# A change to a kernel

A Trainium2 kernel in Tile. Each change is traced through the code before it is run; then its result is given, and at the end why.

## The inputs

From the reference program:

~~~python
D_MODEL = 2048
BATCH = 1
SEQ = 256
DEPTH = 4
GRID_W = 64
CTX_LEN = 256
N_MIXERS = 3
D_BRANCH = D_MODEL
NORM_EPS = 1e-6
FOURIER_GROUPS = 8
HEAD_DIM = 64
N_HEADS = D_BRANCH // HEAD_DIM
N_KV_HEADS = 4
GQA_GROUP = N_HEADS // N_KV_HEADS
WINDOW = 128
BLOCK = 128
BAND = 3 * BLOCK
ROPE_BASE = 10000.0
ATTN_SCALE = HEAD_DIM ** -0.5
NEG_INF = -1e30
ATTN_IN = (N_HEADS + 2 * N_KV_HEADS) * HEAD_DIM + D_BRANCH
CONV_WIDTH = 31
N_FOURIER_LAYERS = (DEPTH + 2) // 3
N_ATTN_LAYERS = (DEPTH + 1) // 3
N_CONV_LAYERS = DEPTH // 3
kernel_name = 'hybrid_fourier_window_conformer_dit'
_drawn_inputs = setup_inputs
def setup_inputs(seed: int = 0) -> dict:
    key = jax.random.key(seed)
    ks = jax.random.split(key, 20)
    f32 = jnp.float32
    def nrm(k, shape, s):
        return jax.random.normal(k, shape, f32) * s
    d, e = D_MODEL, D_BRANCH
    return {
        'x': nrm(ks[0], (BATCH, SEQ, d), 1.0),
        'c': nrm(ks[1], (BATCH, d), 1.0),
        'ctx': nrm(ks[2], (BATCH, CTX_LEN, d), 1.0),
        'c_ctx': nrm(ks[3], (d,), 1.0),
        'norm_g': 1.0 + nrm(ks[4], (DEPTH, d), 0.05),
        'ada_w': nrm(ks[5], (DEPTH, d, 3 * d), 0.5 * d ** -0.5),
        'ada_b': nrm(ks[6], (DEPTH, 3 * d), 0.02),
        'four_w_in': nrm(ks[7], (N_FOURIER_LAYERS, d, 2 * e), d ** -0.5),
        'four_w_out': nrm(ks[8], (N_FOURIER_LAYERS, e, d), e ** -0.5),
        'attn_w_in': nrm(ks[9], (N_ATTN_LAYERS, d, ATTN_IN), d ** -0.5),
        'attn_sink': nrm(ks[10], (N_ATTN_LAYERS, N_HEADS), 0.5),
        'attn_w_out': nrm(ks[11], (N_ATTN_LAYERS, e, d), e ** -0.5),
        'conv_w_in': nrm(ks[12], (N_CONV_LAYERS, d, 3 * e), d ** -0.5),
        'conv_dw_w': nrm(ks[13], (N_CONV_LAYERS, CONV_WIDTH, e), CONV_WIDTH ** -0.5),
        'conv_dw_b': nrm(ks[14], (N_CONV_LAYERS, e), 0.02),
        'conv_ln_g': 1.0 + nrm(ks[15], (N_CONV_LAYERS, e), 0.05),
        'conv_ln_b': nrm(ks[16], (N_CONV_LAYERS, e), 0.02),
        'conv_w_out': nrm(ks[17], (N_CONV_LAYERS, e, d), e ** -0.5),
        'final_g': 1.0 + nrm(ks[18], (d,), 0.05),
    }
def setup_inputs(seed=0):
    import zlib
    import numpy as np
    out = dict(_drawn_inputs(seed))
    spreads = {}
    factors = {'ctx': 4.026,
     'norm_g': 3.09,
     'ada_b': 2.86,
     'attn_sink': 64.0,
     'conv_dw_b': 8.0,
     'conv_ln_g': 7.604,
     'conv_ln_b': 25.312}
    for name, (base, spread) in spreads.items():
        noise = np.random.default_rng([zlib.crc32(name.encode()), seed]).standard_normal(out[name].shape)
        drawn = base * np.exp(spread * noise) if base else spread * noise
        out[name] = __import__('jax').numpy.asarray(drawn.astype(out[name].dtype))
    for name, factor in factors.items():
        out[name] = (out[name] * factor).astype(out[name].dtype)
    return out
~~~

## The kernel

This version passes the check below. Parts that the changes do not touch are left out, as marked.

~~~python
import math
from contextlib import ExitStack
import numpy as np
import concourse.bass as bass
import concourse.tile as tile
from concourse import mybir
from concourse.masks import make_identity
from concourse._compat import with_exitstack
F32 = mybir.dt.float32
F32R = mybir.dt.float32r
BF16 = mybir.dt.bfloat16
AF = mybir.ActivationFunctionType
ALU = mybir.AluOpType
AX = mybir.AxisListType
PSUM = bass.MemoryType.PSUM
P = 128
D = 2048
KT = D // P
EPS = 1e-6
TAPS = 31
# ... lines 21 to 30 stand in the diff
SV = 26
SV1 = 28
SV2 = 22
LASTK = 1
WI = 5
OWN = 1
BS = 3
BS3 = 0
JZ = 8
A0Z = 2
PB1 = 0
# ... lines 42 to 49 stand in the diff
RP = 300
RP2 = 0
FH = 300
FJ = 3
FK = 0
NS1 = 2
TZ = 3
AWB = 4
RB = 4
# ... lines 59 to 64 stand in the diff
               conv_dw_b, conv_ln_g, conv_ln_b, conv_w_out, final_g, dft, rope, maskc, out):
    nc = tc.nc
    mm = nc.tensor.matmul
    cp = ctx.enter_context(tc.tile_pool(name="cp", bufs=1))
    wp = ctx.enter_context(tc.tile_pool(name="wp", bufs=1))
    ps_rs = ctx.enter_context(tc.tile_pool(name="ps_rs", bufs=1, space=PSUM))
    def rs_bank(n="rsb"):
        return ps_rs.tile([P, 512], F32, tag="rs", name=nm(n))
    def pool(st, name, space=None):
        kw = {} if space is None else {"space": space}
        return st.enter_context(tc.tile_pool(name=name, bufs=1, reuse_waits="tile", **kw))
    uid = [0]
    def nm(s):
        uid[0] += 1
        return f"{s}_{uid[0]}"
    def tmp(shape=(P, 512), dt=F32):
        return wp.tile(list(shape), dt, tag="tmp", bufs=TB, name=nm("tmp"))
    ident = cp.tile([P, P], F32, name="ident")
    make_identity(nc, ident)
    ones = cp.tile([P, P], F32, name="ones")
    nc.vector.memset(ones[:], 1.0)
    eps_t = cp.tile([P, 1], F32, name="eps_t")
    nc.vector.memset(eps_t[:], EPS)
    sel = cp.tile([P, 2], F32, name="sel")
    for o in range(2):
        nc.vector.tensor_reduce(sel[:, o:o + 1], ident[:, o:o + 97:32], axis=AX.X, op=ALU.add)
# ... lines 91 to 101 stand in the diff
    colT = cp.tile([P, 64], F32, name="colT")
    modc = [cp.tile([P, 48, 2 if l < 2 else 1], F32, name=f"modc{l}") for l in range(4)]
    def rows_T(dst, srcs, q=nc.scalar):
        n = sum(s.shape[0] for s in srcs)
        t = tmp((P, P))
        o = 0
        for s in srcs:
            q.dma_start(t[o:o + s.shape[0], :], s)
            o += s.shape[0]
        pt = rs_bank("rt")
        nc.tensor.transpose(pt[:, :n], t[:n, :], ident[:n, :n])
        if dst is not None:
            nc.vector.tensor_copy(dst, pt[:, :n])
        return pt
    def w_rows(w, k0, c0, n=2):
        return w[k0 * P:(k0 + n) * P, c0:c0 + 512].rearrange("(k p) c -> p k c", p=P)
    def w_pairs(w, g, c0):
        return w[g * 256:(g + 1) * 256, c0:c0 + 512].rearrange("(p e) c -> p e c", e=2)
    wbox = [None, None, 0, None, 0]
    every = [0, 0]
    def w_piece(src, deint=False, lo_eng=None, n=2, prio=SPLIT_PRIO):
        pl, nb = wbox[0], 2
        if wbox[3] is not None:
            wbox[4] += 1
            if wbox[4] % 3 == 1:
                pl, nb = wbox[3], 1
        raw = pl.tile([P, 2, 512], F32, tag="raw", bufs=nb, name=nm("raw"))
        if isinstance(src, list):
            for b, v in enumerate(src):
                nc.sync.dma_start(raw[:, :, b * 256:(b + 1) * 256], v)
        else:
            nc.sync.dma_start(raw[:, 0:n, :], src)
        pl, nb = wbox[0], 2
        if wbox[1] is not None:
            wbox[2] += 1
            if wbox[2] % 3 == 1:
                pl, nb = wbox[1], 1
        hi = pl.tile([P, 2, 512], F32R, tag="whi", bufs=nb, name=nm("whi"))
        lo = pl.tile([P, 2, 512], F32R, tag="wlo", bufs=nb, name=nm("wlo"))
        if deint:
            iv = raw[:, 0:n, :].rearrange("p k (g i e) -> p (k g) i e", g=2, e=2)
            hv = hi[:, 0:n, :].rearrange("p k (g e i) -> p (k g) i e", g=2, e=2)
            lv = lo[:, 0:n, :].rearrange("p k (g e i) -> p (k g) i e", g=2, e=2)
        else:
            iv, hv, lv = raw[:], hi[:], lo[:]
        eng = lo_eng or nc.vector
        if every[0] and lo_eng is None:
            every[1] += 1
            if every[1] % every[0] == 0:
                eng = nc.gpsimd
        with tc.high_priority(offset=prio):
            parts = n if eng is nc.vector else 1
            h = iv.shape[1] // parts
            for a in range(parts):
                c = slice(a * h, (a + 1) * h)
                nc.scalar.copy(hv[:, c], iv[:, c])
                eng.tensor_sub(lv[:, c], iv[:, c], hv[:, c].bitcast(F32))
        return hi, lo
    def gemm_T(outs, piece, rhs, kts, pump=None, span=(0, KT), n=2):
        for i, kt in enumerate(kts):
            whi, wlo = piece(kt)
            for ci, (o, first) in enumerate(outs):
                for k in range(n):
                    hh, hl = rhs(kt + k)
                    a, b = whi[:, k, ci * P:(ci + 1) * P], wlo[:, k, ci * P:(ci + 1) * P]
                    st = first and kt + k == span[0]
                    mm(o, a, hh, start=st, stop=False, skip_group_check=True)
                    mm(o, a, hl, start=False, stop=False, skip_group_check=True)
                    mm(o, b, hh, start=False, stop=kt + k == span[1] - 1, skip_group_check=True)
            if pump:
                pump()
    def outs4(banks):
        return [(b[:], True) for b in banks]
    def outs2(banks):
        return [(b[:, 256 * h:256 * h + 256], h == 0) for b in banks for h in range(2)]
    def gemm_N(accs, piece, lhs, kts, pump=None):
        for i, kt in enumerate(kts):
            whi, wlo = piece(kt)
            for m, acc in enumerate(accs):
                for k in range(2):
                    hh, hl = lhs(kt + k, m)
                    st = kt + k == 0
                    mm(acc[:], hh, whi[:, k, :], start=st, stop=False)
                    mm(acc[:], hh, wlo[:, k, :], start=False, stop=False)
                    mm(acc[:], hl, whi[:, k, :], start=False, stop=kt + k == KT - 1)
            if pump:
                pump()
    def ada_tiles(k, n, j, pl, pa):
        w = 2 * P * n
        for q in range(4):
            if j == 0 and q > 1:
                aw = wp.tile([P, D // 2], F32, tag="aw", bufs=AWB, name=nm("aw"))[:].rearrange("p (k c) -> p k c", k=4)
            else:
                aw = pl.tile([P, 4, 512], F32, tag="aw", bufs=2, name=nm("aw"))
            for i in range(2):
                c0 = (1 - i) * D + P * k
                nc.sync.dma_start(aw[:, :, i * P * n:(i + 1) * P * n],
                                  ada_w[0, q * 512:(q + 1) * 512, c0:c0 + P * n].rearrange("(k p) c -> p k c", p=P))
            for g in range(4):
                cs = csil[:, 4 * q + g, :] if q else csil0[:, g, :]
                mm(pa[32 * g:32 * g + cs.shape[-1], :w], cs, aw[:, g, :w],
# ... lines 203 to 205 left out
        with tc.high_priority(offset=FH if j < FJ else 0):
            a = tmp()
            nc.scalar.copy(a[:, :w], pa[:, :w])
            for i in range(2 * n):
                mm(pa[:, 2 * i:2 * i + 2], a[:, i * P:(i + 1) * P], sel[:], start=True, stop=True)
            for i, c0 in enumerate((16 + k, k)):
                dst = modc[0][:, c0:c0 + n, :]
                nc.vector.tensor_add(dst, pa[:, 2 * n * i:2 * n * (i + 1)].rearrange("p (k o) -> p k o", o=2),
                                     adabT[:, c0:c0 + n].unsqueeze(2).to_broadcast([P, n, 2]))
                if i == 0:
                    nc.vector.scalar_tensor_tensor(dst, dst, 1.0, ngT[:, k:k + n].unsqueeze(2).to_broadcast([P, n, 2]),
                                                   op0=ALU.add, op1=ALU.mult)
        yield
    def ada_group(l, s, st):
        pa = acc = None
        for kt in range(KT):
            aw = st.get(l, s, kt)
            if st.pe:
                fp = pa is None
# ... lines 225 to 232 stand in the diff
            else:
                cc = csil[:, kt, 0:1]
                fd = acc is None
                if fd:
                    acc = cp.tile([P, D], F32, tag="adacc", name=nm("adacc"))
                w = D // 2
                for i in range(2):
                    cs = slice(w * i, w * i + w)
                    if fd:
                        ins = nc.vector.tensor_scalar(acc[:, cs], aw[i][:], cc, None, op0=ALU.mult)
                    else:
                        ins = nc.vector.scalar_tensor_tensor(acc[:, cs], aw[i][:], cc, acc[:, cs],
                                                             op0=ALU.mult, op1=ALU.add)
                    if ada_v.behind is not None:
                        tc.add_manual_dep(ins.ins, ada_v.behind.ins.name,
                                          mybir.DependencyInfo(mybir.DependencyClass.NoSync, mybir.DependencyReason.DATA),
                                          reason="the start of a layer goes first")
                        ada_v.behind = None
            yield
        no = 2 if acc is None else 1
        if acc is not None:
            fp = pa is None
# ... lines 255 to 261 stand in the diff
        for j in range(4):
            mm(pa[:, 8 * j:8 * j + 8], a[:, j * P:(j + 1) * P], sel8[:], start=True, stop=True, skip_group_check=True)
        no = min(no, 2 if l < 2 else 1)
        dst = modc[l][:, 16 * s:16 * s + 16, 0:no]
        c0 = 48 * l + 16 * s
        for o in range(no):
            dv = modc[l][:, 16 * s:16 * s + 16, o].rearrange("p (g j) -> p g j", g=4)
            nc.vector.tensor_add(dv, pa[:, :32].rearrange("p (j g o) -> p g j o", g=4, o=2)[:, :, :, o],
                                 adabT[:, c0:c0 + 16].rearrange("p (g j) -> p g j", g=4))
        if s == 1:
            g = ngT[:, 16 * l:16 * l + 16].unsqueeze(2).to_broadcast([P, 16, no])
            nc.vector.scalar_tensor_tensor(dst, dst, 1.0, g, op0=ALU.add, op1=ALU.mult)
        yield
    psa_box = [None]
    class Stream:
# ... lines 277 to 280 left out
        def get(self, l, s, kt):
            aw = []
            for h in range(2):
                t = wp.tile([P, D // 2], F32, tag="aw", bufs=AWB, name=nm("aw"))
                c0 = s * D + h * (D // 2)
                nc.sync.dma_start(t[:], ada_w[l, kt * P:(kt + 1) * P, c0:c0 + D // 2])
# ... lines 287 to 291 left out
        def pump(self, k):
# ... lines 293 to 303 left out
        def plan(self, quarters, steps):
            self.rate = max(0.0, (4 * quarters - self.done) / steps)
            self.goal = 4 * quarters
        def step(self):
            if self.done < self.goal:
                self.pump(self.rate)
            elif self.open:
                self.close()
        def until(self, l, s):
            need = KT * (self.todo.index((l, s)) + 1)
            self.credit = 0.0
            self.pump(max(0, need - self.done))
            if self.done == need:
                self.close()
    ada_a = Stream(True, [(0, 2), (1, 0), (1, 1)])
    ada_v = Stream(False, [(1, 2)] + [(l, s) for l in (2, 3) for s in range(3)])
    def shift(l, kt, o):
        return modc[l][:, kt, o:o + 1]
    def scale(l, kt, o):
# ... lines 323 to 329 stand in the diff
        dg = tmp()
        nc.vector.tensor_scalar(dg[:, :P], ident[:], r[:, 0:1], None, op0=ALU.mult)
# ... lines 332 to 337 stand in the diff
        nc.scalar.copy(rs[:], pt[:, :256])
        return rs
    class Stats:
        def __init__(self, tag="ss", eng=None, late=False):
# ... lines 342 to 349 stand in the diff
            elif self.k:
                self.eng.tensor_add(self.ss[:], self.ss[:], dst[:, :256])
            self.k += 1
            if self.late:
                return
            if self.k == KT - LASTK:
                self.pt = rs_bank("pss")
                self.col(self.ss)
            elif self.k > KT - LASTK:
                self.col(dst)
        def flush(self):
            self.pt = rs_bank("pss")
            for i, t in enumerate([self.ss] + self.last):
                self.col(t, i == 0, i == len(self.last))
        def col(self, t, first=None, stop=None):
            first = self.k == KT - LASTK if first is None else first
            stop = self.k == KT if stop is None else stop
            for m in range(2):
                mm(self.pt[:, m:m + 1], t[:, m * P:(m + 1) * P], ones[:, 0:1],
# ... lines 369 to 376 stand in the diff
    built = [None]
    def build_h(xt, rs, l, kt, o, hh, hl):
        t = tmp()
        n = xt.shape[-1]
        nc.vector.scalar_tensor_tensor(t[:, :n], xt, scale(l, kt, o), rs, op0=ALU.mult, op1=ALU.mult)
        nc.scalar.activation(hh, t[:, :n], AF.Identity, bias=shift(l, kt, o), scale=1.0)
        built[0] = nc.vector.scalar_tensor_tensor(hl, t[:, :n], shift(l, kt, o), hh.bitcast(F32),
# ... lines 384 to 402 stand in the diff
            nc.scalar.copy(hx[kt][:, :, 256:WX], self.sh[:, kt, :].unsqueeze(2).to_broadcast([P, 2, WX - 256]))
        def rhs(self, kt):
            return hx[kt][:, 0, :], hx[kt][:, 1, :]
        def norm(self, st):
            with tc.high_priority(offset=CH):
                st.flush()
                r = wp.tile([P, 4], F32, tag="rcol", bufs=2, name=nm("rcol"))
                nc.scalar.activation(r[:, :2], st.cols()[:, 0:2], AF.Sqrt, bias=eps_t[:], scale=1.0 / D)
                nc.vector.reciprocal(r[:, :2], r[:, :2])
                dg = tmp()
                nc.scalar.mul(dg[:, :P], ident[:], r[:, 0:1])
                nc.scalar.mul(dg[:, P:2 * P], ident[:], r[:, 1:2])
            yield
            with tc.high_priority(offset=CH):
                self.prs = rs_bank("prs")
                mm(self.prs[:, :256], ones[:], dg[:, :256], start=True, stop=True)
                self.rs = cp.tile([P, 256], F32, tag="ss", name=nm("rstd"))
                nc.scalar.copy(self.rs[:], self.prs[:, :256])
            yield
        def build(self, n):
            for kt in range(self.done, min(KT, self.done + n)):
                build_h(xT[kt][:], self.rs[:], self.l, kt, 0, hx[kt][:, 0, 0:256], hx[kt][:, 1, 0:256])
            self.done = min(KT, self.done + n)
        def leave(self, dst, bank, func, i):
            col = self.col[:, i:i + 1]
            nc.scalar.copy(col, bank[:, 256:257])
            t = tmp()
            nc.vector.tensor_mul(t[:, :256], bank[:, 0:256], self.rs[:])
            nc.scalar.activation(dst, t[:, :256], func, bias=col, scale=1.0)
    def boundary(st, l, hold=False):
        def build(kt, rs):
            build_h(xT[kt][:], rs, l, kt, 0, *new_hx(kt))
        def first(prs):
            build(0, prs)
            build(1, prs)
        with tc.high_priority(offset=CH):
            rs = st.rstd(first)
            for kt in range(2, HPK):
                build(kt, rs[:])
        ada_v.behind = built[0]
        if hold:
            yield
        for kt in range(HPK, KT):
            build(kt, rs[:])
    def split(hh, hl, src):
        nc.scalar.copy(hh, src)
        nc.vector.tensor_sub(hl, src, hh.bitcast(F32))
    xT = [cp.tile([P, 256], F32, name=f"xT{k}") for k in range(KT)]
    def load_dft(pl):
        raw = tmp()
        raw2 = tmp()
# ... lines 454 to 459 left out
    def fourier_u(accs, tabs, wk, psd, ys, w, dtag):
# ... lines 461 to 464 left out
        for t, b in zip(u2, accs[2:]):
            nc.scalar.copy(t[:], b[:])
        for s in range(w // 256):
            if s:
                us = split_r(u2)
            bs = [psd.tile([P, 512], F32, tag=dtag, bufs=2, name=nm("pb")) for _ in range(2)]
            for g in range(2):
                yield
                for p in range(2):
                    cs = slice(g * 256 + p * P, g * 256 + p * P + P)
                    o = bs[p][:, 256 * g:256 * g + 256]
                    for m, (uh, ul) in enumerate(us):
                        mm(o, uh[:, cs], tm[0][m], start=m == 0, stop=False)
                        mm(o, uh[:, cs], tm[1][m], start=False, stop=False)
                        mm(o, ul[:, cs], tm[0][m], start=False, stop=m == 1)
            t2 = tmp()
            nc.scalar.copy(t2[:], bs[1][:])
# ... lines 482 to 533 left out
    hxp = ctx.enter_context(tc.tile_pool(name="hxp", bufs=1, reuse_waits="tile"))
# ... lines 535 to 545 left out
    psD = pool(l0, "psD0", PSUM)
    psa_box[0] = pool(l0, "psada0", PSUM)
# ... lines 548 to 554 left out
        return ada_tiles(*steps[j], j, aw0, psa_box[0].tile([P, 512], F32, tag="ada", name=nm("pa")))
# ... lines 556 to 564 left out
    def to_channels(s, w):
        for i, t in enumerate(nat[s]):
# ... lines 567 to 573 left out
            if m:
                for kk in range(w // 256):
                    pt = psA.tile([P, 512], F32, tag="acc", bufs=4, name=nm("pxt"))
# ... lines 577 to 601 left out
    wi = four_w_in[0]
# ... lines 603 to 605 left out
    h0 = [(hxp.tile([P, 512], F32R, tag=f"hx{k}", name=nm("hh")),
           hp.tile([P, 512], F32R, tag=f"hl{k}", name=nm("hl"))) for k in range(KT)]
# ... lines 608 to 613 left out
        for kt in range(steps[j][0], sum(steps[j])):
# ... lines 615 to 618 left out
    for o in range(2):
        if o:
            rs[1] = to_channels(1, 512)
        cs = slice(256 * o, 256 * o + 256)
        with tc.high_priority(offset=CH):
            h_start(0, (o,))
        for cg in range(4):
            if cg % 2:
                next(nxt)
            banks = [psA.tile([P, 512], F32, tag="acc", bufs=4, name=nm("accz")) for _ in range(2)]
            for ci, (oo, first) in enumerate(outs2(banks)):
                hh, hl = (t[:, cs] for t in h0[0])
# ... lines 631 to 648 left out
        for cg in range(4):
# ... lines 650 to 653 left out
            accs = [psA.tile([P, 512], F32, tag="acc", bufs=4, name=nm("accz")) for _ in range(4)]
# ... lines 655 to 672 left out
    wk = pool(l0, "wk0")
    tabs = load_dft(wk)
    rbox[0] = wk
    yh = [None] * KT
    def split_y0(kt):
        yh[kt] = (hxp.tile([P, 512], F32R, tag=f"hx{kt}", name=nm("yh")),
# ... lines 679 to 688 left out
    for cg in range(4):
        accs = [psA.tile([P, 512], F32, tag="acc", bufs=4, name=nm("accu")) for _ in range(4)]
# ... lines 691 to 708 left out
    st, stc = Stats(), Stats("ssc")
    def res0(accs, cg, o):
        for ci in range(4):
            kt = 4 * cg + ci
            dst, sc = (cTk(kt), stc) if o else (xT[kt][:], st)
# ... lines 714 to 716 left out
    for cg in range(4):
        accs = [psA.tile([P, 512], F32, tag="acc", bufs=4, name=nm("acco")) for _ in range(4)]
        def piece(kt):
# ... lines 720 to 723 left out
        if cg == 3:
            sqrt_table(st.ss[:, 0:1])
            tail = {kt: piece(kt) for kt in range(KT - 4, KT, 2)}
            for o in range(2):
                cs = slice(256 * o, 256 * o + 256)
# ... lines 729 to 738 left out
    for _ in bnd:
# ... lines 740 to 743 left out
    wk = pool(l1, "wk1")
# ... lines 745 to 773 left out
    wi = attn_w_in[0]
    at = ExitStack()
# ... lines 776 to 778 left out
    pump1 = ada_v.step
# ... lines 780 to 782 left out
        return psA.tile([P, 512], F32, tag="acc", bufs=3, name=nm(n))
# ... lines 784 to 791 left out
    def do_q(g):
        accs = [accA("accq") for _ in range(2)]
# ... lines 794 to 803 left out
        for i in range(4):
            pt = psT("pqt")
# ... lines 806 to 814 left out
    def do_kv():
        for kt in range(KT):
            build_h(cTk(kt), rsc[:], 1, kt, 1, hc[kt // 2][:, 0, kt % 2, :], hc[kt // 2][:, 1, kt % 2, :])
        pt = psT("sinkp")
        mm(pt[:, :32], ones[0:1, :], sk1[:], start=True, stop=True)
        nc.vector.tensor_scalar(nsink[:], pt[:, :32], -1.0, None, op0=ALU.mult)
        accs = [accA("acckv"), psSS("acckv"), psSS("acckv"), psS.tile([P, 512], F32, tag="o", name="acckv")]
        gemm_N(accs, lambda kt: w_piece(w_rows(wi, kt, D)), lhs1, range(0, KT, 2))
        for m in range(4):
# ... lines 824 to 835 left out
            for hl, dst in ((0, kTh), (1, kTl)):
                pt = psT("pkt")
# ... lines 838 to 843 left out
    on = [None] * 16
    npt = [0]
    def do_attn(g, qT):
# ... lines 847 to 850 left out
        for i in range(4):
            pTs = []
            for h in (2 * i, 2 * i + 1):
# ... lines 854 to 856 left out
                for m in range(2):
# ... lines 858 to 868 left out
                    pt = psT("ppt")
                    for k in range(4):
                        nc.tensor.transpose(pt[:, k * P:(k + 1) * P], pe[:, k * P:(k + 1) * P], ident[:])
                    (nc.vector.tensor_copy if m else nc.scalar.copy)(
                        pT[:, :, m, :], pt[:].rearrange("p (k q) -> p k q", k=4))
            po = psS.tile([P, 512], F32, tag="o", name=nm("po"))
            for k in range(4):
                for h in range(2):
                    mm(po[64 * h:64 * h + 64, :256], vt[k][:, g * 64:(g + 1) * 64],
# ... lines 878 to 880 left out
            for m in range(2):
# ... lines 882 to 888 left out
                nc.tensor.transpose(po[:, 256 + m * P:256 + (m + 1) * P], eb[:].rearrange("p h d -> p (h d)"),
                                    ident[:])
            rb = wk.tile([P, 256], F32, tag="rb", bufs=2, name=nm("rb"))
            nc.scalar.copy(rb[:], po[:, 256:])
            j = 4 * g + i
            if j % 2 == 0:
                on[j // 2] = pc_.tile([P, 2, 256], F32, tag=f"cT{j // 2}", name=nm("on"))
# ... lines 896 to 902 left out
    yh = [None] * 8
    def rhsx(kt):
        return hx[kt][:, 0, 0:256], hx[kt][:, 1, 0:256]
    for g in range(4):
        accs = [accA("accz") for _ in range(2)]
        gemm_T(outs2(accs), lambda kt: w_piece(w_rows(wi, kt, 2560 + g * 512)), rhsx, range(0, KT, 2), pump1)
        for i in range(2):
            sz = tmp()
# ... lines 911 to 915 left out
            yh[2 * g + i] = t
# ... lines 917 to 919 left out
    psa_box[0] = pool(xs, "psada2", PSUM)
    def acc2(s, n=2):
        return [psA.tile([P, 512], F32, tag="acc", bufs=4, name=nm(s)) for _ in range(n)]
    def out_proj(l, piece, rhs, pmp, after, nxt=None):
        st = Stats(late=nxt is not None)
        dfr = None
        for cg in range(4):
            pm = pmp
            if cg == 3 and nxt:
                dfr = nxt()
                todo = iter(range(12))
                def pm():
                    pmp()
                    for kt in [k for k in (next(todo, None), next(todo, None)) if k is not None]:
                        dfr.start(kt)
                outs = outs2(acc2("acco"))
            elif cg == 3:
                sqrt_table(st.ss[:, 0:1])
                bk = acc2("acco", 3)
                outs = [(bk[0][:, :256], True), (bk[0][:, 256:], False), (bk[1][:, :256], True), (bk[2][:, :256], True)]
            else:
                outs = outs2(acc2("acco"))
            gemm_T(outs, lambda kt: piece(kt, cg), rhs, range(0, KT, 2), pm)
            for ci in range(4):
                kt = 4 * cg + ci
                nc.vector.scalar_tensor_tensor(xT[kt][:], outs[ci][0], gate(l, kt, 0), xT[kt][:],
                                               op0=ALU.mult, op1=ALU.add)
                if cg == 3 and nxt:
                    dfr.start(kt)
                st.add(xT[kt][:])
# ... lines 950 to 976 stand in the diff
    l2 = ExitStack()
    hp = pool(l2, "h2")
    wk = pool(l2, "wk2")
    psD = pool(l2, "psD2", PSUM)
    wi = conv_w_in[0]
    NP = 256 + 2 * PAD
    gp = [wk.tile([P, NP], F32, tag=f"gp{i}", name=f"gp{i}") for i in range(4)]
    for t in gp:
        nc.gpsimd.memset(t[:], 0.0)
# ... lines 986 to 1030 stand in the diff
            nc.gpsimd.tensor_mul(gt[:, PAD:PAD + 256], sa[:, 256 * ci:256 * ci + 256], sg[:, 256 * ci:256 * ci + 256])
            pv = psD.tile([P, 512], F32, tag="cv", bufs=2, name=nm("pv"))
            if T0A:
                nc.scalar.activation(pv[:, :256], gt[:, 0:256], AF.Identity, bias=colT[:, kt:kt + 1],
                                     scale=dwT[:, kt, 0:1])
            else:
                nc.vector.tensor_scalar(pv[:, :256], gt[:, 0:256], dwT[:, kt, 0:1], colT[:, kt:kt + 1],
                                    op0=ALU.mult, op1=ALU.add)
            for t in range(1, TAPS):
                nc.vector.scalar_tensor_tensor(pv[:, :256], gt[:, t:t + 256], dwT[:, kt, t:t + 1], pv[:, :256],
                                               op0=ALU.mult, op1=ALU.add)
            nc.scalar.copy(cv[kt][:], pv[:, :256])
            if kt == 0:
                nc.vector.tensor_copy(csum[:], pv[:, :256])
            elif CSP > kt:
                nc.gpsimd.tensor_add(csum[:], cv[kt][:], csum[:])
            else:
                nc.vector.tensor_add(csum[:], pv[:, :256], csum[:])
    def ln_part():
        for _ in range(LNW):
# ... lines 1051 to 1077 stand in the diff
        between.step()
        pump2()
# ... lines 1080 to 1086 stand in the diff
            nc.scalar.activation(zt[:], accs[i][:], AF.Silu)
            zall += [zt[:, :256], zt[:, 256:]]
        if cg == LNP:
            between.put(ln_part())
    between.finish()
    ada_v.plan(T2O, SV2)
    def nxt3():
        ada_v.until(3, 1)
        ada_v.plan(T3S, 8)
        return Deferred(3)
    st, dfr = out_proj(2, lambda kt, cg: w_piece(w_rows(conv_w_out[0], kt, cg * 512)),
                       lambda kt: (yh[kt][:, 0, :], yh[kt][:, 1, :]), pump2, None, nxt3)
    l2.close()
    l3 = ExitStack()
    hp = pool(l3, "h3")
    wk = pool(l3, "wk3")
    psD = pool(l3, "psD3", PSUM)
    tabs = load_dft(wk)
    wi = four_w_in[1]
    ys = [hp.tile([P, 2, 256], F32, tag=f"y{g}", name=f"y3_{g}") for g in range(8)]
    yh = [hp.tile([P, 2, 256], F32R, tag=f"yh{k}", name=f"yh3_{k}") for k in range(KT)]
    ada_v.plan(28, 60)
    rbox[0] = wk
    def pump5():
# ... lines 1111 to 1114 left out
        ada_v.step()
    def pump5u():
        ada_v.step()
        dfr.build(2)
    def split_y3(cg):
        between.finish()
        for kt in range(4 * cg, 4 * cg + 4):
            split(yh[kt][:, 0, :], yh[kt][:, 1, :], ys[kt // 2][:, kt % 2, :])
    for cg in range(4):
        def piece_z(kt):
            return w_piece(w_rows(wi, kt, D + cg * 512), deint=True)
        if cg:
            accs = acc2("accz")
            gemm_T(outs2(accs), piece_z, rhsx, range(0, KT, 2), pump5)
# ... lines 1129 to 1131 left out
        else:
            banks = acc2("accz") + [psD.tile([P, 512], F32, tag="cv", bufs=2, name=nm("accz")) for _ in range(2)]
            first_chunk(dfr, st, banks, piece_z, pump5)
            for i, b in enumerate(banks):
                dfr.leave(ys[i // 2][:, i % 2, :], b, AF.Silu, i)
        accs = acc2("accu")
        gemm_N(accs, lambda kt: w_piece(w_rows(wi, kt, cg * 512)),
               lambda kt, m: (hx[kt][:, 0, m * P:(m + 1) * P], hx[kt][:, 1, m * P:(m + 1) * P]),
               range(0, KT, 2), pump5u if cg == 0 else ada_v.step)
        between.put(fourier_u(accs, tabs, wk, psD, ys[2 * cg:2 * cg + 2], 256, "cv"))
    ada_v.until(3, 2)
# ... lines 1143 to 1148 left out
    onat = [[wk.tile([P, 512], F32, name=f"on{m}_{q}") for q in range(4)] for m in range(2)]
    xg = {}
    def fin(kt):
        t = wk.tile([P, 256], F32, tag="xg", bufs=5, name=nm("xg"))
        nc.scalar.mul(t[:], xT[kt][:], colT[:, 48 + kt:49 + kt])
        xg[kt] = t
        if kt % 4 == 3:
            for m in range(2):
                pt = psD.tile([P, 512], F32, tag="cv", bufs=2, name=nm("pfin"))
                for k in range(4):
                    nc.tensor.transpose(pt[:, k * P:(k + 1) * P], xg[kt - 3 + k][:, m * P:(m + 1) * P], ident[:])
                nc.vector.tensor_copy(onat[m][kt // 4][:], pt[:])
    st = out_proj(3, lambda kt, cg: w_piece(w_pairs(four_w_out[1], kt // 2, cg * 512)),
                  lambda kt: (yh[kt][:, 0, :], yh[kt][:, 1, :]), pump6, fin)
    rf = wk.tile([P, 2], F32, name="rf")
    nc.scalar.activation(rf[:], st.cols()[:, 0:2], AF.Sqrt, bias=eps_t[:], scale=1.0 / D)
# ... lines 1165 to 1172 left out
def _dft():
# ... lines 1174 to 1176 left out
    cs = [(np.cos(w * n * (2 * s + e)), np.sin(w * n * (2 * s + e))) for e in range(2)]
# ... lines 1178 to 1221 left out
~~~

## The check

Each version is built for the chip and then run in the instruction-level simulator with its race detector on. The run must end, and the outputs must be finite and agree with the reference within bounds. A version can fail by a data race, a semaphore race, a deadlock, NaN or inf, wrong values, a read of memory that it has not written, or a refusal by the build. The simulator fills memory that was never written with NaN and refuses most reads of bytes that still belong to an earlier tile. Tile gives a tile its slot at its first write; tiles of one tag take their slots in the order in which the code first writes them, while other ready work may be reordered; a deadlock over slots is found when the kernel is built.

## Change 1, to the kernel above

~~~diff
--- before.py
+++ after.py
@@ -21,10 +21,12 @@
 PAD = TAPS // 2
 SPLIT_PRIO = 300
 A0U = 7.5
-T0U = 8.5
-T0O = 12
-T1 = 18
-T1O = 22
+T0U = 6.5
+T0O = 9
+T1 = 14.25
+T1O = 18.25
+T2 = 21
+T2Z = 21
 T2O = 24
 T3S = 24.5
 SA = 22
@@ -42,8 +44,6 @@
 PB1O = 0
 PB2 = 0
 CSP = 15
-LSP = 0
-MSP = 0
 T0A = 1
 LNW = 4
 EV3 = 2
@@ -59,6 +59,7 @@
 TB = 3
 CH = 300
 HPK = 6
+NORM = 3, 4
 @with_exitstack
 def dit_kernel(ctx: ExitStack, tc: tile.TileContext, x, c, ctxt, c_ctx, norm_g, ada_w, ada_b,
                four_w_in, four_w_out, attn_w_in, attn_sink, attn_w_out, conv_w_in, conv_dw_w,
@@ -91,11 +92,8 @@
     sel8 = cp.tile([P, 8], F32, name="sel8")
     nc.vector.tensor_copy(sel8[:].rearrange("p (g o) -> p g o", g=4),
                           ident[:].rearrange("p (g r) -> p g r", g=4)[:, :, 0:2])
-    one0 = cp.tile([P, 32], F32, name="one0")
-    nc.gpsimd.memset(one0[:], 0.0)
-    nc.gpsimd.memset(one0[:, 0:1], 1.0)
     csil = cp.tile([P, KT, 2], F32, name="csil")
-    csil0 = cp.tile([P, 4, 32], F32, tag="csil0", name="csil0")
+    csil0 = cp.tile([P, 4, 32], F32, name="csil0")
     nc.gpsimd.memset(csil0[:], 0.0)
     adabT = cp.tile([P, 192], F32, name="adabT")
     ngT = cp.tile([P, 64], F32, name="ngT")
@@ -225,8 +223,12 @@
                 if fp:
                     pa = psa_box[0].tile([P, 512], F32, tag="ada", name=nm("pa"))
                 cs = csil[:, kt, :]
-                if fp:
+                if fp and kt < 4:
                     cs = csil0[:, kt, :]
+                elif fp:
+                    cs = wp.tile([P, 40], F32, tag="cpad", name="cpad")[:, :32]
+                    nc.vector.memset(cs, 0.0)
+                    nc.vector.tensor_copy(cs[:, 0:2], csil[:, kt, :])
                 for g in range(4):
                     mm(pa[32 * g:32 * g + cs.shape[-1], :], cs, aw[g // 2][:, 512 * (g % 2):512 * (g % 2) + 512],
                        start=fp, stop=kt == KT - 1, skip_group_check=True)
@@ -255,7 +257,7 @@
             if fp:
                 pa = rs_bank("pa")
             for g in range(4):
-                mm(pa[32 * g:32 * g + 32, :], one0[:], acc[:, 512 * g:512 * g + 512],
+                mm(pa[32 * g:32 * g + 32, :], ones[:, :32], acc[:, 512 * g:512 * g + 512],
                    start=fp, stop=True, skip_group_check=True)
         a = tmp()
         nc.scalar.copy(a[:], pa[:])
@@ -323,7 +325,7 @@
         return modc[l][:, 16 + kt, o:o + 1]
     def gate(l, kt, o):
         return modc[l][:, 32 + kt, o:o + 1]
-    def rstd_bc(sc, tag="ss", first=None):
+    def rstd_bc(sc, tag="ss", first=None, keep=False):
         r = wp.tile([P, 4], F32, tag="rcol", bufs=2, name=nm("rcol"))
         nc.scalar.activation(r[:, :2], sc, AF.Sqrt, bias=eps_t[:], scale=1.0 / D)
         nc.vector.reciprocal(r[:, :2], r[:, :2])
@@ -332,6 +334,8 @@
         nc.scalar.mul(dg[:, P:2 * P], ident[:], r[:, 1:2])
         pt = rs_bank("prs")
         mm(pt[:, :256], ones[:], dg[:, :256], start=True, stop=True)
+        if keep:
+            return pt[:, :256]
         if first:
             first(pt[:, :256])
         rs = cp.tile([P, 256], F32, tag=tag, name=nm("rstd"))
@@ -342,8 +346,10 @@
             self.k, self.tag, self.eng, self.late = 0, tag, eng or nc.vector, late
             self.ss = cp.tile([P, 256], F32, tag=tag, name=nm("ss"))
             self.last = []
-        def add(self, src):
-            dst = self.ss if self.k == 0 else tmp()
+        def add(self, src, out=None):
+            if self.k == 0 or self.k >= KT - LASTK:
+                out = None
+            dst = self.ss if self.k == 0 else tmp() if out is None else out
             nc.scalar.square(dst[:, :256], src)
             if self.k >= KT - LASTK:
                 self.last.append(dst)
@@ -369,8 +375,8 @@
                    start=first and m == 0, stop=stop, skip_group_check=True)
         def cols(self):
             return self.pt
-        def rstd(self, first=None):
-            return rstd_bc(self.cols()[:, 0:2], self.tag, first)
+        def rstd(self, first=None, keep=False):
+            return rstd_bc(self.cols()[:, 0:2], self.tag, first, keep)
     def sqrt_table(s):
         t = wp.tile([P, 4], F32, tag="rcol", bufs=2, name=nm("warm"))
         nc.scalar.activation(t[:, 0:1], s, AF.Sqrt)
@@ -384,19 +390,19 @@
                                                   op0=ALU.add, op1=ALU.subtract)
     hx = [None] * KT
     WX = 258
-    def new_hx(kt):
-        hx[kt] = hxp.tile([P, 2, WX], F32R, tag=f"hx{kt}", name=nm("hx"))
+    def new_hx(kt, w=256):
+        hx[kt] = hxp.tile([P, 2, w], F32R, tag=f"hx{kt}", name=nm("hx"))
         return hx[kt][:, 0, 0:256], hx[kt][:, 1, 0:256]
     class Deferred:
         def __init__(self, l):
             self.l, self.rs, self.done = l, None, 0
-            t = cp.tile([P, 128], F32, tag="csil0", name=nm("sh"))
-            self.sh, self.col = t[:, 0:2 * KT].rearrange("p (k r) -> p k r", r=2), t[:, 64:68]
+            t = wp.tile([P, 40], F32, tag="cpad", name=nm("sh"))
+            self.sh, self.col = t[:, 0:2 * KT].rearrange("p (k r) -> p k r", r=2), t[:, 32:36]
             sv = modc[l][:, 0:16, 0]
             nc.scalar.copy(self.sh[:, :, 0].bitcast(F32R), sv)
             nc.vector.tensor_sub(self.sh[:, :, 1], sv, self.sh[:, :, 0])
         def start(self, kt):
-            hh, hl = new_hx(kt)
+            hh, hl = new_hx(kt, WX)
             nc.scalar.activation(hh, xT[kt][:], AF.Identity, scale=scale(self.l, kt, 0))
             nc.vector.scalar_tensor_tensor(hl, xT[kt][:], scale(self.l, kt, 0), hh.bitcast(F32),
                                            op0=ALU.mult, op1=ALU.subtract)
@@ -950,27 +956,27 @@
                 if after:
                     after(kt)
         return (st, dfr) if nxt else st
-    def first_chunk(dfr, st, banks, piece, pump, third=None):
+    def first_chunk(dfr, st, banks, piece, pump):
         norm = dfr.norm(st)
         step = [0]
         def pm():
             pump()
             i = step[0]
             step[0] += 1
-            if i in (1, 2):
+            if i in NORM:
                 next(norm)
-            elif i == 3 and third:
-                third()
-            elif i > 3:
+            elif i > NORM[1]:
                 dfr.build(2)
         gemm_T([(b[:, 0:WX], True) for b in banks], piece, dfr.rhs, range(0, KT, 2), pm)
     ada_v.until(1, 2)
+    ada_v.plan(T1O, SV1)
+    if not PB1O:
+        every[0] = 0
+    st = out_proj(1, lambda kt, cg: w_piece(w_rows(attn_w_out[0], kt, cg * 512)),
+                  lambda kt: (yh[kt // 2][:, 0, kt % 2, :], yh[kt // 2][:, 1, kt % 2, :]), pump1, None)
     ada_v.until(2, 1)
-    ada_v.plan(T1O, SV1)
+    list(boundary(st, 2))
     every[0] = 0
-    st, dfr = out_proj(1, lambda kt, cg: w_piece(w_rows(attn_w_out[0], kt, cg * 512)),
-                       lambda kt: (yh[kt // 2][:, 0, kt % 2, :], yh[kt // 2][:, 1, kt % 2, :]), pump1, None,
-                       lambda: Deferred(2))
     l1.close()
     cst.close()
     wbox[1] = wbox[3] = pool(xs, "wB")
@@ -986,45 +992,34 @@
     cv = [wk.tile([P, 256], F32, tag=f"cv{k}", name=f"cv{k}") for k in range(KT)]
     csum = wk.tile([P, 256], F32, name="csum")
     dwT = wk.tile([P, KT, 32], F32, name="dwT")
-    dwr = [wk.tile([P, 512], F32, tag="zt", bufs=8, name=nm("dwr")) for _ in range(4)]
-    for i, t in enumerate(dwr):
-        nc.scalar.dma_start(t[:TAPS, :], conv_dw_w[0, :, i * 512:(i + 1) * 512])
     def load_dw():
-        pt = psa_box[0].tile([P, 512], F32, tag="ada", name="pdw")
         for i in range(4):
+            t = tmp((TAPS, 512))
+            nc.scalar.dma_start(t[:TAPS, :], conv_dw_w[0, :, i * 512:(i + 1) * 512])
+            pt = psD.tile([P, 512], F32, tag="cv", bufs=2, name=nm("pdw"))
             for k in range(4):
-                c0 = P * i + 32 * k
-                nc.tensor.transpose(pt[:, c0:c0 + TAPS], dwr[i][:TAPS, k * P:(k + 1) * P], ident[:TAPS, :TAPS])
-        nc.vector.tensor_copy(dwT[:, :, :TAPS], pt[:].rearrange("p (k t) -> p k t", t=32)[:, :, :TAPS])
+                nc.tensor.transpose(pt[:, k * 32:k * 32 + TAPS], t[:TAPS, k * P:(k + 1) * P], ident[:TAPS, :TAPS])
+            nc.vector.tensor_copy(dwT[:, 4 * i:4 * i + 4, :TAPS],
+                                  pt[:, :128].rearrange("p (k t) -> p k t", t=32)[:, :, :TAPS])
     cnt = [0]
     def lo_eng():
         cnt[0] += 1
         return nc.vector if cnt[0] <= PB2 else nc.gpsimd
+    ada_v.pe = True
+    ada_v.plan(T2, 64)
     pump2 = ada_v.step
-    ada_v.plan(T1O, 64)
     def piece_ga(kt, cg):
         return w_piece([wi[kt * P:(kt + 2) * P, c0:c0 + 256].rearrange("(k p) c -> p k c", p=P)
                         for c0 in (cg * 256, D + cg * 256)], lo_eng=lo_eng())
-    def pump2b():
-        pump2()
-        dfr.build(2)
     for cg in range(8):
-        if cg:
-            accs = acc2("accg")
-        else:
-            banks = acc2("accg") + [psD.tile([P, 512], F32, tag="cv", bufs=2, name=nm("accg")) for _ in range(2)]
+        accs = acc2("accg")
         sa = wk.tile([P, 512], F32, tag="sa", bufs=2, name=nm("sa"))
         sg = wk.tile([P, 512], F32, tag="sg", bufs=2, name=nm("sg"))
-        if cg:
-            gemm_T(outs2(accs), lambda kt: piece_ga(kt, cg), rhsx, range(0, KT, 2), pump2b if cg == 1 else pump2)
-            nc.scalar.copy(sa[:], accs[0][:])
-            nc.scalar.activation(sg[:], accs[1][:], AF.Sigmoid)
-        else:
-            first_chunk(dfr, st, banks, lambda kt: piece_ga(kt, 0), pump2, load_dw)
-            for i in range(2):
-                dfr.leave(sa[:, 256 * i:256 * i + 256], banks[i], AF.Identity, i)
-            for i in range(2):
-                dfr.leave(sg[:, 256 * i:256 * i + 256], banks[2 + i], AF.Sigmoid, 2 + i)
+        gemm_T(outs2(accs), lambda kt: piece_ga(kt, cg), rhsx, range(0, KT, 2), pump2)
+        if cg == 0:
+            load_dw()
+        nc.scalar.copy(sa[:], accs[0][:])
+        nc.scalar.activation(sg[:], accs[1][:], AF.Sigmoid)
         for ci in range(2):
             kt = 2 * cg + ci
             gt = gp[kt % 4]
@@ -1051,27 +1046,29 @@
             yield
         pmean = psD.tile([P, 512], F32, tag="cv", bufs=2, name="pmean")
         mm(pmean[:, :256], ones[:], csum[:], start=True, stop=True)
-        mean = wk.tile([P, 256], F32, name="mean")
-        nc.scalar.mul(mean[:], pmean[:, :256], 1.0 / D)
-        st2 = Stats(eng=nc.gpsimd if LSP else None)
+        nc.scalar.mul(pmean[:, :256], pmean[:, :256], 1.0 / D)
+        psq = psD.tile([P, 512], F32, tag="cv", bufs=2, name="psq")
+        st2 = Stats()
         yield
         for kt in range(KT):
-            (nc.gpsimd if kt < MSP else nc.vector).tensor_sub(cv[kt][:], cv[kt][:], mean[:])
-            st2.add(cv[kt][:])
+            nc.vector.tensor_sub(cv[kt][:], cv[kt][:], pmean[:, :256])
+            st2.add(cv[kt][:], psq[:, 256 * (kt % 2):256 * (kt % 2) + 256])
             if kt % 3 == 2:
                 yield
-        rs2 = st2.rstd()
+        rs2 = st2.rstd(keep=True)
         yield
         for kt in range(KT):
             while kt >= len(zall):
                 yield
-            nc.vector.tensor_mul(cv[kt][:], cv[kt][:], rs2[:])
+            nc.vector.tensor_mul(cv[kt][:], cv[kt][:], rs2)
             nc.scalar.activation(cv[kt][:], cv[kt][:], AF.Silu, bias=colT[:, 32 + kt:33 + kt],
                                  scale=colT[:, 16 + kt:17 + kt])
             nc.vector.tensor_mul(cv[kt][:], cv[kt][:], zall[kt])
             split(yh[kt][:, 0, :], yh[kt][:, 1, :], cv[kt][:])
             if kt % 2:
                 yield
+    ada_v.pe = False
+    ada_v.plan(T2Z, 32)
     yh = [hp.tile([P, 2, 256], F32R, tag=f"yh{k}", name=f"yh2_{k}") for k in range(KT)]
     zall = []
     def pump2z():
@@ -1080,7 +1077,7 @@
     LNP = 0
     for cg in range(4):
         accs = acc2("accz")
-        gemm_T(outs2(accs), lambda kt: w_piece(w_rows(wi, kt, 2 * D + cg * 512), lo_eng=lo_eng()), rhsx,
+        gemm_T(outs2(accs), lambda kt: w_piece(w_rows(wi, kt, 2 * D + cg * 512), lo_eng=nc.gpsimd if cg < 2 else None), rhsx,
                range(0, KT, 2), pump2z)
         for i in range(2):
             zt = wk.tile([P, 512], F32, tag="zt", bufs=8, name=nm("zt"))
~~~

### Trace

1. Hunks in order.
 - Constants: T0U, T0O, T1 and T1O become lower goals; T2, T2Z and NORM are added; LSP and MSP go.
 - `one0` goes. `csil0` loses its explicit tag.
 - `ada_group`: a first PE step at kt >= 4 builds a padded `cpad` tile in `wp`. The closing sum uses `ones[:, :32]`.
 - `rstd_bc`/`Stats.rstd`: `keep` returns the PSUM slice. `Stats.add` gains `out`.
 - `new_hx` takes a width. `Deferred` moves its tile to tag `cpad`, [P, 40].
 - `first_chunk`: norm steps move to 3 and 4; `third` goes.
 - Layer 1 to 2: `Deferred(2)` is replaced by `boundary(st, 2)`.
 - `load_dw` goes through `tmp` and `psD` `cv`. All eight conv chunks take the plain path. `ada_v.pe` is True for them and False afterwards.
 - `ln_part`: the mean stays in `pmean`, squares go to `psq` (both tag `cv`), and rstd stays in the `rs` bank.
 - The z gemm picks gpsimd for cg < 2, else the default.

2. Goals. `plan` multiplies by 4. The groups of `ada_v`, 16 steps each, end at 16 (1,2), 32 (2,0), 48 (2,1), 64 (2,2), 80 (3,0), 96 (3,1) and 112 (3,2). T1 = 57 and T1O = 73, so `out_proj(1)` with 32 pumps and SV1 = 28 carries 57 to 73. `boundary(st, 2)` needs 48, and `ada_v.until(2, 1)` precedes it. Gate 2 needs 64 and is met before `out_proj(2)`. T2 = 84 is spread over 8*8 = 64 conv pumps. T2Z is also 84, so the z phase has at most a rounding leftover.

3. The PE switch: which step is first? At 73, group (3,0) has used kt 0..8 on VectorE, so `acc` exists and `pa` is None. At kt = 9 `fp` is True, and `csil0[:, 9, :]` would be outside [P, 4, 32]. The added branch `elif fp:` covers it: `memset(cs, 0.0)`, then `cs[:, 0:2]` from `csil[:, 9, :]`. All 32 columns that the matmul reads are written, and `csil` is long complete. Should the count land inside kt < 4, `csil0` serves.

4. PSUM bits of that group. With kt = 9 there are four matmuls, one per 32-row quadrant, `start=True`, 32 columns each. Every row of the bank gets data, rows 2..31 of a quadrant being zeros. kt = 10..15 write 2 rows with start False and add. The tail sees `pa` set, so `fp` is False and `mm(..., ones[:, :32], acc[...], start=False)` adds the column sum to all 32 rows. The Trainium skill's PSUM page states the clearing per bank and quadrant, so the four starts do not disturb one another.

5. Does `ones` in place of `one0` corrupt a row that is read? `sel8` takes rows 32g and 32g+1. Row 32g holds c's result plus the acc sum, as before. Row 32g+1 is now polluted, but `no = 2 if acc is None else 1` limits the read to o = 0 whenever `acc` exists. The suspicion closes on that line.

6. Group (3,1) begins at 80 with kt = 0 on PE and reads `csil0[:, 0, :]`. Formerly `Deferred` reused that slot; now its tile comes from `cpad`. Steps 80..83 run on PE, the rest on VectorE after `ada_v.pe = False`. `fd` is then `acc is None`, so the first vector step is a `tensor_scalar` that writes `acc`. The tail adds it into the existing `pa`. The `ada` slot stays with this tile until 96. `load_dw` no longer takes that tag, so nobody queues there in between.

7. `cpad` has one slot. The (3,0) tile is last read by its four matmuls; the next user is `Deferred(3)` in `out_proj(2)`, much later. Its layout is 2*16 = 32 columns for `sh`, then `t[:, 32:36]`; `leave` uses i = 0..3. All fit in 40.

8. `new_hx` widths. `boundary` writes 256 columns and `rhsx` reads 0:256. `Deferred.start` asks for WX = 258, and its fill `256:WX` and `rhs` use the full width. No 256-wide tile meets a 258-wide read in the printed lines.

9. `first_chunk` in layer 3. i = 3 flushes, i = 4 makes `rs`; i = 5, 6, 7 build kt 0..5. Are those overwritten before being read raw? At i = 5 the gemm has passed pairs 0..5 (kt 0..11), so no. In `gemm_N` with `pump5u`, at the start of pair p the count built is 6 + 2p, against 2p + 2 needed: first trip 6 >= 2, last (p = 7) 16 >= 16 after clamping. `leave` runs after i = 7, with `self.rs` set at i = 4. No stale read.

10. `out_proj(1)` with `nxt` None takes the `cg == 3` path: `outs` marks `(bk[0][:, 256:], False)`, so the second half of that bank does not clear the first's bits. `Stats` is not late, so `pt` exists at k = 15 and `boundary` reads complete columns. In `boundary`, `first` reads the PSUM `prs` as the only PSUM tensor input.

11. `load_dw`: t is [31, 512]; each transpose gives [128, 31] at k*32. The copy reads `[:, :, :TAPS]` only, so the unwritten column 31 of each block is skipped. `dwT` fills 4i..4i+3 for i = 0..3, before the first use `dwT[:, kt, 0:1]` of cg 0.

12. `ln_part` in PSUM. `pmean` is written by matmul and scaled in place by ScalarE; `tensor_sub` takes cv from SBUF and one PSUM input, which is legal. Squares: k = 0 goes to `ss`, k = 1..14 to alternating halves of `psq` in fp32, k = 15 to `tmp`, because `self.k >= KT - LASTK` sets `out = None`. Does TensorE ever read `psq`? `col` gets `self.ss` and that `tmp`, so never. ScalarE writing one half while VectorE reads the other is the same bank; Tile orders same-bank accesses of two engines within a tensor.

13. Do two `cv` slots deadlock? `pmean` and `psq` fill both. The conv `pv` tiles all precede them in code, the z accumulators are tag `acc` of `psA`, and layer 3 has its own pool. Nothing that `ln_part` waits for needs a `cv` slot.

14. The kept rstd holds the sole `rs` slot while the muls wait for `zall`. Could another `rs_bank` be written in between and block? The only ongoing user would be an `ada_v` tail, but the count is parked near 84 and (3,1) has `pa` already, so its tail skips `rs_bank`. Even a queued tile would not stop z gemm, `zt` or the muls, none of which needs a new slot of `rs` or `tmp`. `between.finish()` ends the reads before `out_proj(2)`. No cycle.

15. The `ss` chain: boundary's `rs`, then `st2.ss`, then `out_proj(2)`'s `ss`; each predecessor's readers are traced earlier. `ada_v.behind` set by `boundary(st, 2)` waits until the next vector step and gives an edge to an older VectorE instruction, so it points backwards only.

16. Space: `one0` (128 B) goes, `cpad` (160 B) comes, `mean` (1 KiB) goes. Growth is tiny and the full total cannot be formed. PSUM keeps the same pools.

17. Weighing: no fault was found. The riskiest new access is the PE start at kt = 9 into `pa`, closed by the zeroed 32-column `cpad` and by `no = 1`; next comes the retained `rs` bank, closed by the parked goal of 84. Left-out lines of `Stream` and a tight SBUF remain as doubt. The forecast is that the version passes.

Verdict before the run: it passes the check (chance of passing: 85 in 100).

### Result

The version passed the check. It also gave the right result on a Trainium2 chip.

## Why change 1 passed

A near version deadlocked:

~~~text
DeadlockException: Deadlock detected!
Tile cpad_11474 (needed by I-11475, InstMemset from kernel.py::233) is waiting for a slot of tag 'csil0' of pool 'cp' (bufs=1); all of that tag's slots are held by csil0_82.
Tile aw_2103_12045 (needed by I-12046, InstDMACopy from kernel.py::291) is waiting for a slot of tag 'aw' of pool 'wp' (bufs=4); all of that tag's slots are held by aw_2042_11469, aw_2043_11471, aw_2077_11775, aw_2078_11777.
Tile whi_2427_15292 (needed by I-15294, InstTensorCopy from kernel.py::158) is waiting for a slot of tag 'whi' of pool 'wB' (bufs=1); all of that tag's slots are held by whi_2415_15189.
[cut]
~~~

From that version to this one:

~~~diff
--- before.py
+++ after.py
@@ -93,9 +93,6 @@
     nc.vector.tensor_copy(sel8[:].rearrange("p (g o) -> p g o", g=4),
                           ident[:].rearrange("p (g r) -> p g r", g=4)[:, :, 0:2])
-    one0 = cp.tile([P, 32], F32, name="one0")
-    nc.gpsimd.memset(one0[:], 0.0)
-    nc.gpsimd.memset(one0[:, 0:1], 1.0)
     csil = cp.tile([P, KT, 2], F32, name="csil")
-    csil0 = cp.tile([P, 4, 32], F32, tag="csil0", name="csil0")
+    csil0 = cp.tile([P, 4, 32], F32, name="csil0")
     nc.gpsimd.memset(csil0[:], 0.0)
     adabT = cp.tile([P, 192], F32, name="adabT")
@@ -230,5 +227,5 @@
                     cs = csil0[:, kt, :]
                 elif fp:
-                    cs = cp.tile([P, 128], F32, tag="csil0", name="cpad")[:, :32]
+                    cs = wp.tile([P, 40], F32, tag="cpad", name="cpad")[:, :32]
                     nc.vector.memset(cs, 0.0)
                     nc.vector.tensor_copy(cs[:, 0:2], csil[:, kt, :])
@@ -261,5 +258,5 @@
                 pa = rs_bank("pa")
             for g in range(4):
-                mm(pa[32 * g:32 * g + 32, :], one0[:], acc[:, 512 * g:512 * g + 512],
+                mm(pa[32 * g:32 * g + 32, :], ones[:, :32], acc[:, 512 * g:512 * g + 512],
                    start=fp, stop=True, skip_group_check=True)
         a = tmp()
@@ -400,6 +397,6 @@
         def __init__(self, l):
             self.l, self.rs, self.done = l, None, 0
-            t = cp.tile([P, 128], F32, tag="csil0", name=nm("sh"))
-            self.sh, self.col = t[:, 0:2 * KT].rearrange("p (k r) -> p k r", r=2), t[:, 64:68]
+            t = wp.tile([P, 40], F32, tag="cpad", name=nm("sh"))
+            self.sh, self.col = t[:, 0:2 * KT].rearrange("p (k r) -> p k r", r=2), t[:, 32:36]
             sv = modc[l][:, 0:16, 0]
             nc.scalar.copy(self.sh[:, :, 0].bitcast(F32R), sv)
~~~

The easiest place to break is the padded start in `ada_group`. The goal of 73 leaves group (3,0) at kt = 9 when `ada_v.pe` turns True, so `cpad` is first written there. Group (3,1) starts on TensorE at kt = 0 and reads `csil0[:, 0, :]` afterwards, so `csil0` must stay live past that write. `wp.tile([P, 40], F32, tag="cpad", name="cpad")` gives the pad its own slot.

The near version took `cp.tile([P, 128], F32, tag="csil0", name="cpad")`. The message says that `cpad_11474`, needed by I-11475 (InstMemset), waits for the one slot of `csil0`, held by `csil0_82`. The holder can be released only after its last reader, the later start of (3,1).

The cycle closes through `aw`: `aw_2103_12045` waits while four tiles hold all four slots. Likely they are the two-tile loads of kt = 9 and 10, whose matmuls wait for the pad, so the loads for (3,1) never come. The `whi` wait is likely a consequence.

The deciding rule is a tile's slot at its first write, on tags with `bufs` slots; it comes from the stated check and the message. The near version gave no program. The passing version also ran correctly on the chip.

The trace in hindsight. The forecast was right. Steps 3, 6 and 7 decide it: the pad starts at kt = 9, (3,1) still reads `csil0[:, 0, :]`, and `cpad` has its own slot whose next user comes much later. They speak of values and slots; the deadlock that sharing would cause is left unnamed.

Recounted: 4 x 18.25 = 73, 4 x 21 = 84, 8 x 8 = 64 pumps, 6 + 2p built against 2p + 2 needed, 160 B for the pad.

Steps 2, 3, 6 and 14 lean on left-out `Stream` lines for exact counts. The result settles the doubts about those lines and about SBUF space for this build.

To carry over. When a new tile is put in a single-slot tag, find the last read of the tile that holds the slot, in code order. If that read comes after the new tile's first write and behind work that needs the new tile, expect a slot deadlock, so check that the tag is separate.
